# A change to a kernel

A Trainium2 kernel in raw Bass. Each change is traced through the code before it is run; then its result is given, and at the end why.

## The inputs

From the reference program:

~~~python
D_MODEL = 2048
BATCH = 1
SEQ = 512
DEPTH = 1
DEC_BATCH = 8
DEC_SEQ = 4
PAST_LEN = 4096
PAGE_SIZE = 128
D_RNN = D_MODEL // 2
RNN_HEADS = 8
RNN_HEAD_DIM = D_RNN // RNN_HEADS
RNN_CONV_W = 4
LRU_C = 8.0
D_CONV = D_MODEL // 2
CONV_W = 31
N_KEYS = 128
N_EXPERTS = N_KEYS * N_KEYS
PEER_HEADS = 8
PEER_TOPK = 16
D_KEY = 256
D_HALF = D_KEY // 2
PEER_BLOCK = 128
EPS = 1e-6
IN_COLS = 2 * D_RNN + 2 * D_CONV + 2 * D_MODEL
kernel_name = 'hawk_conformer_peer_hybrid_step'
_drawn_inputs = setup_inputs
def setup_inputs(seed: int = 0) -> dict:
    key = jax.random.key(seed)
    ks = jax.random.split(key, 32)
    nrm = jax.random.normal
    f32 = jnp.float32
    u_lam = jax.random.uniform(ks[10], (DEPTH, D_RNN), f32, 0.9, 0.999)
    sig_lam = u_lam ** (1.0 / LRU_C)
    lam = jnp.log(sig_lam) - jnp.log1p(-sig_lam)
    return {
        'x_prompt': nrm(ks[0], (BATCH, SEQ, D_MODEL), f32),
        'x_sample': nrm(ks[1], (DEC_BATCH, DEC_SEQ, D_MODEL), f32),
        'state_rnn_conv': nrm(ks[2], (DEPTH, DEC_BATCH, RNN_CONV_W - 1, D_RNN), f32),
        'state_rnn_h': 0.5 * nrm(ks[3], (DEPTH, DEC_BATCH, D_RNN), f32),
        'state_cm_conv': 0.5 * nrm(ks[4], (DEPTH, DEC_BATCH, CONV_W - 1, D_CONV), f32),
        'g_mix': 1.0 + 0.02 * nrm(ks[5], (DEPTH, D_MODEL), f32),
        'w_in': nrm(ks[6], (DEPTH, D_MODEL, IN_COLS), f32) * D_MODEL ** -0.5,
        'w_rconv': nrm(ks[7], (DEPTH, RNN_CONV_W, D_RNN), f32) * RNN_CONV_W ** -0.5,
        'b_rconv': 0.01 * nrm(ks[8], (DEPTH, D_RNN), f32),
        'w_r': nrm(ks[9], (DEPTH, RNN_HEADS, RNN_HEAD_DIM, RNN_HEAD_DIM), f32) * RNN_HEAD_DIM ** -0.5,
        'b_r': 0.01 * nrm(ks[11], (DEPTH, D_RNN), f32),
        'w_i': nrm(ks[12], (DEPTH, RNN_HEADS, RNN_HEAD_DIM, RNN_HEAD_DIM), f32) * RNN_HEAD_DIM ** -0.5,
        'b_i': 0.01 * nrm(ks[13], (DEPTH, D_RNN), f32),
        'lam': lam,
        'w_a': nrm(ks[14], (DEPTH, D_RNN, D_MODEL), f32) * D_RNN ** -0.5,
        'w_cconv': nrm(ks[15], (DEPTH, CONV_W, D_CONV), f32) * CONV_W ** -0.5,
        'b_cconv': 0.01 * nrm(ks[16], (DEPTH, D_CONV), f32),
        'ln_g': 1.0 + 0.02 * nrm(ks[17], (DEPTH, D_CONV), f32),
        'ln_b': 0.01 * nrm(ks[18], (DEPTH, D_CONV), f32),
        'w_b': nrm(ks[19], (DEPTH, D_CONV, D_MODEL), f32) * D_CONV ** -0.5,
        'w_out': nrm(ks[20], (DEPTH, D_MODEL, D_MODEL), f32) * D_MODEL ** -0.5,
        'g_ffn': 1.0 + 0.02 * nrm(ks[21], (DEPTH, D_MODEL), f32),
        'w_q': nrm(ks[22], (DEPTH, D_MODEL, PEER_HEADS * D_KEY), f32) * D_MODEL ** -0.5,
        'keys1': nrm(ks[23], (DEPTH, PEER_HEADS, N_KEYS, D_HALF), f32) * D_HALF ** -0.5,
        'keys2': nrm(ks[24], (DEPTH, PEER_HEADS, N_KEYS, D_HALF), f32) * D_HALF ** -0.5,
        'u_tab': nrm(ks[25], (DEPTH, N_EXPERTS, D_MODEL), f32) * D_MODEL ** -0.5,
        'v_tab': 0.25 * nrm(ks[26], (DEPTH, N_EXPERTS, D_MODEL), f32),
        'g_final': 1.0 + 0.02 * nrm(ks[27], (D_MODEL,), f32),
    }
def setup_inputs(seed=0):
    import zlib
    import numpy as np
    out = dict(_drawn_inputs(seed))
    spreads = {}
    factors = {'b_r': 21.518,
     'b_i': 8.0,
     'b_cconv': 4.781,
     'ln_g': 4.267,
     'ln_b': 7.125,
     'g_ffn': 3.164,
     'g_final': 7.938}
    for name, (base, spread) in spreads.items():
        noise = np.random.default_rng([zlib.crc32(name.encode()), seed]).standard_normal(out[name].shape)
        drawn = base * np.exp(spread * noise) if base else spread * noise
        out[name] = __import__('jax').numpy.asarray(drawn.astype(out[name].dtype))
    for name, factor in factors.items():
        out[name] = (out[name] * factor).astype(out[name].dtype)
    return out
~~~

## The kernel

This version passes the check below. Parts that the changes do not touch are left out, as marked.

~~~python
import concourse.bass as bass
from concourse import mybir
from contextlib import ExitStack
F32 = mybir.dt.float32
F32R = mybir.dt.float32r
I32 = mybir.dt.int32
U32 = mybir.dt.uint32
ALU = mybir.AluOpType
ACT = mybir.ActivationFunctionType
AX = mybir.AxisListType
P = 128
D = 2048
DC = D // P
CH = 1024
CC = CH // P
TP = 512
NB, NS = 8, 4
TS = NB * NS
# ... lines 19 to 29 left out
HEADS = 8
TOPK = 16
UNITS = 4 * HEADS + 2
SLOTS = 4
EPS = 1e-6
LRU_C = 8.0
LOW = -3.0e38
PAIR = ((0, 1), (2, 3))
NA, NBT = P + TS, 3 * P
COLS = (slice(NBT, T), slice(0, NBT))
WIDTH = (NA, NBT)
TILES = (slice(0, 2), slice(2, 5))
UNITS_A = HEADS + 2
UNITS_B = 3 * HEADS
ROWS_A = UNITS_A * TOPK
SLOTS_U, SLOTS_V = 3, 2
V_LAG = TOPK + 2
# ... lines 47 to 53 stand in the diff
PER_CHUNK = 20 + CW + 4
ARENA_AT = 16512
ARENA = 53072
KP = 8
PIECE = KP * P
R_WR, R_BR, R_BRG, R_BIG, R_LAM = 0, 4, 5, 6, 7
R_WC, R_BC, R_LNG, R_LNB, R_GM = 8, 39, 40, 41, 42
R_SRC, R_SH, R_N = 44, 68, 76
E_RCP, E_CCP, E_HP, E_RCS, E_CCS, E_HS, E_N = 0, 3, 33, 34, 58, 90, 98
def steps_branch(m):
    return 14 + 12 * m, 26 + 12 * m
def steps_out(j):
# ... lines 66 to 71 stand in the diff
    def mark(self, ins):
        ins.then_inc(self.sem, 1)
        self.n += 1
    def link(self, ins, alone=False):
        self.mark(ins)
        self.eng.wait_ge(self.sem, self.base + self.n)
        if alone:
            part(self.eng)
    def before(self, back):
        self.eng.wait_ge(self.sem, self.base + self.n + 1 - back)
    def enter(self, i, per):
        self.start, self.per = self.base + self.n, per
        self.base, self.n = i * per + self.start, 0
    def leave(self, trips):
        assert self.n == self.per, (self.n, self.per)
        self.base, self.n = self.start + trips * self.per, 0
def part(eng):
    eng.nop(nofuse=True)
def hybrid_step(nc, x_prompt, x_sample, state_rnn_conv, state_rnn_h, state_cm_conv, g_mix, w_in,
# ... lines 91 to 100 left out
    u_rows = u_tab.rearrange("l e d -> (l e) d")
    v_rows = v_tab.rearrange("l e d -> (l e) d")
    xs_rows = x_sample.rearrange("b s d -> (b s) d")
    xs_out = y_sample.rearrange("b s d -> (b s) d")
    with ExitStack() as ctx:
        def sb(name, n, dt=F32):
            return ctx.enter_context(nc.sbuf_tensor(name, [P, n], dt))
        def sem(name):
            return ctx.enter_context(nc.semaphore(name))
# ... lines 110 to 156 left out
        u_b = [region(at, D) for at in (o_w + 4 * PIECE, o_w + 6 * PIECE, o_u, 2 * D)]
        v_b = [region(at, D) for at in (o_u + D, o_u + 2 * D, 3 * D, o_2)]
        xfb = [region(at, D) for at in (o_w, o_w + 2 * PIECE, o_h)]
        xf = [xa[:, 0, :], xa[:, 1, :], xfb[0], xfb[1], xfb[2]]
# ... lines 161 to 163 left out
        def xn_tile(u):
            return xna[:, u >> 3, :] if u < UNITS_A else xnb[:, (u - UNITS_A) >> 3, :]
        def xnt(g, k):
            return xnta[:, k, :] if g == 0 else xntb[k // CC][:, k % CC, :]
        def scores(u):
            if HEADS <= u < UNITS_A:
                return sc_s[:, u - HEADS]
            t, h = (3, u) if u < HEADS else divmod(u - UNITS_A, HEADS)
# ... lines 172 to 176 left out
        diag = reg_k.rearrange("p (k m) -> p k m", m=P)
        rows = reg_d[:, 0:CH]
# ... lines 179 to 186 left out
        rg, th, t1, t2, cg = (cut(T) for _ in range(5))
# ... lines 188 to 200 left out
        w_all = cutm(UNITS * TOPK)
        idx_all = cutm(UNITS * TOPK).bitcast(I32)
# ... lines 203 to 206 left out
        ident = sel[:, 0, :]
# ... lines 208 to 210 left out
        sp_a, sp_b, sp_c, sp_d = (small[:, 16 + 8 * j:24 + 8 * j] for j in range(4))
        ssq, rstd, eps = small[:, 48:53], small[:, 56:61], small[:, 64:65]
        mask = small[:, 68:72]
        at2 = [0]
        def cutf(n, dt=None):
            at2[0] += n
            v = reg_g[:, at2[0] - n:at2[0]]
            return v if dt is None else v.bitcast(dt)
        eq = cutf(512)
        scur = eq[:, 0:256].rearrange("p (s k) -> p s k", s=2)
        swork, cwork = eq[:, 256:512].rearrange("p (s k) -> p s k", s=2), eq[:, 256:512]
        cand = cutf(256)
        top = cutf(32).rearrange("p (s k) -> p s k", s=2)
        topi = cutf(32, U32).rearrange("p (s k) -> p s k", s=2)
        topf = cutf(32).rearrange("p (s k) -> p s k", s=2)
        sv, si = cutf(16), cutf(16, U32)
# ... lines 227 to 233 stand in the diff
        assert at2[0] <= 1216
        ps = ctx.enter_context(nc.psum_tensor("ps", [P, 4, 1024], F32))
        halves = [ps[:, j, :].rearrange("p (a n) -> p a n", a=2)[:, :, 0:TH] for j in range(4)]
        def bank(b):
            return ps[:, b // 2, 512 * (b % 2):512 * (b % 2) + 512]
        acc = [ps[:, 2 * j:2 * j + 2, :].rearrange("p a n -> p (a n)") for j in range(2)]
        const_ready = sem("const_ready")
        rows_in, cm_in, keys_in = sem("rows_in"), sem("cm_in"), sem("keys_in")
        x_in = [sem(f"x_in{t}") for t in range(NT)]
        ssq_ready, rms_sqrt, xn_ready = sem("ssq_ready"), sem("rms_sqrt"), sem("xn_ready")
        stagedT, staged_read = sem("stagedT"), sem("staged_read")
        xT_done, xT_act, xT_dve = sem("xT_done"), sem("xT_act"), sem("xT_dve")
        exp_lam, lam_abs, lru_ready = sem("exp_lam"), sem("lam_abs"), sem("lru_ready")
        w_landed = [sem(f"w_landed{s}") for s in range(4)]
        hi_ready = [sem(f"hi_ready{s}") for s in range(4)]
        lo_ready = [sem(f"lo_ready{s}") for s in range(4)]
# ... lines 250 to 264 left out
        ga_done, gb_done, ba_done, bb_done = sem("ga_done"), sem("gb_done"), sem("ba_done"), sem("bb_done")
        sga_ready, sgb_ready = sem("sga_ready"), sem("sgb_ready")
        a_gated, merged_ready = sem("a_gated"), sem("merged_ready")
        out_done = sem("out_done")
        outT_ready = [sem(f"outT_ready{j}") for j in range(2)]
        outX_done = [sem(f"outX_done{j}") for j in range(2)]
        x1_ready = [sem(f"x1_ready{j}") for j in range(2)]
        gffn_in, gfin_in = sem("gffn_in"), sem("gfin_in")
        q_done = sem("q_done")
        qT_ready = [sem(f"qT_ready{j}") for j in range(2)]
        s_done = [sem(f"s_done{j}") for j in range(2)]
        s_read = [sem(f"s_read{j}") for j in range(2)]
        s4_read = [sem(f"s4_read{j}") for j in range(2)]
        sc_zero = sem("sc_zero")
        ua_landed = [sem(f"ua_landed{s}") for s in range(SLOTS_U)]
        va_landed = [sem(f"va_landed{s}") for s in range(SLOTS_V)]
# ... lines 281 to 288 stand in the diff
        out_p, out_a = sem("out_p"), sem("out_a")
        dve_step, pool_step = sem("dve_step"), sem("pool_step")
        pe_counts = [ca_done, cb_done, xr_done, yr_done, igate_done, ga_done, gb_done, ba_done, bb_done,
                     *outX_done, *s_done, *half_used, w_used, out_used, q_used]
        act_counts = [rg_ready, ig_ready, cg_ready, sga_ready, sga_ready, sgb_ready, sgb_ready,
                      *outT_ready, *qT_ready, *s_read]
        dve_counts = [glu_ready, ha_ready, xcv_ready, merged_ready, merged_ready, a_gated, a_gated, w_ready,
                      *x1_ready, *s4_read]
        x1_d = nc.dram_tensor("x1_kept", (P, 3 * D), F32, kind="Internal").ap()
        block = ctx.enter_context(nc.Block())
        @block.sync
        def _(sp):
            for t in range(NT - 1):
                sp.dma_start(xt[:, t, :], x_prompt[0, t * P:(t + 1) * P, :]).then_inc(x_in[t], 16)
            for g in range(4):
                sp.dma_start(xt[g * TS:(g + 1) * TS, NT - 1, :], xs_rows).then_inc(x_in[NT - 1], 16)
            for r, src in [(R_WR, w_rconv[0]), (R_BR, b_rconv), (R_BRG, b_r), (R_BIG, b_i), (R_LAM, lam),
# ... lines 306 to 308 left out
                sp.dma_start(rows[r:r + src.shape[0], :], src).then_inc(rows_in, 16)
            def piece(s, w, half, col, free):
                sp.wait_ge(*free)
                part(sp)
                cols = bass.ds(col, P) if not isinstance(col, int) else slice(col, col + P)
# ... lines 314 to 318 left out
            with sp.Fori(0, CC) as c:
# ... lines 320 to 328 left out
            def columns(w, col, ks, frees, s0=0):
                for n, free in enumerate(frees):
                    sp.wait_ge(*free)
                    part(sp)
                    cols = bass.ds(col, 2 * P) if not isinstance(col, int) else slice(col, col + 2 * P)
# ... lines 334 to 341 left out
            def branch_weights(g, freed):
                branch_pieces(0, g, freed)
                with sp.Fori(1, PAIRS) as i:
                    row, used = i * 2 + (DC * g + 1), i * 8 + 8 * PAIRS * g
                    branch_pieces(i, g, ((w_used, used), (ba_done, row), (w_used, used + 1), (bb_done, row)))
            def out_weights(g, between):
# ... lines 348 to 350 left out
                with sp.Fori(1, PAIRS) as i:
# ... lines 352 to 354 left out
            def query_weights(g):
# ... lines 356 to 358 left out
                with sp.Fori(1, HEADS) as i:
                    used = i * 3 + (3 * HEADS * g + 1)
                    columns(w_q_v, i * 2 * P, 0, ((q_used, used - 2), (q_used, used - 1), (q_used, used),
                                                  (q_done, i + (HEADS * g + 2))))
# ... lines 363 to 377 left out
            branch_weights(1, ((q_used, used - 2), (q_used, used - 1), (q_used, used), (q_done, HEADS + 2)))
# ... lines 379 to 382 left out
            sp.wait_ge(q_done, 2 * HEADS + 2)
            sp.wait_ge(x1_out, 16)
            kept = x1_d.rearrange("p (k t n) -> p k t n", t=3, n=P)
            for t in range(3):
                sp.dma_start(xfb[t].rearrange("p (k n) -> p k n", n=P), kept[:, :, t, :]).then_inc(x1_back, 16)
            sp.dma_start(gfin, g_final.partition_broadcast(P)).then_inc(gfin_in, 16)
            for n, (dst, t) in enumerate(((y_prompt[0, 3 * P:4 * P, :], 0), (xs_out, 1), (y_prompt[0, 0:P, :], 2),
# ... lines 390 to 394 left out
        def _(pool):
# ... lines 396 to 400 left out
            step.link(nc.gpsimd.affine_select(out=ident, in_=ident, compare_op=ALU.not_equal, fill=1.0,
                                              base=0, pattern=[[-1, P]], channel_multiplier=1))
            for g in range(4):
                q = slice(g * TS, (g + 1) * TS)
                step.link(nc.gpsimd.memset(mask[q, g:g + 1], 1.0))
                step.link(nc.gpsimd.tensor_copy(sel[q, 1, 0:TS], ident[q, q]))
# ... lines 407 to 416 left out
            def gather(rows_ap, slot, landed, idx, k):
                part(pool)
                pool.indirect_dma_start(out=slot, out_offset=None, in_=rows_ap,
                                        in_offset=bass.IndirectOffsetOnAxis(ap=idx[:, k:k + 1], axis=0)
                                        ).then_inc(landed, 16)
# ... lines 422 to 427 left out
            pool.wait_ge(xp_ready, 5)
            pool.dma_start(xa[:, 0, :], x_prompt[0, NBT:TP, :]).then_inc(x_again, 16)
            for g in range(4):
                pool.dma_start(xa[g * TS:(g + 1) * TS, 1, :], xs_rows).then_inc(x_again, 16)
            pool.wait_ge(silu_ready, 2 * CC)
            pool.wait_ge(exT_read, 1)
            for p in range(ROWS_A + V_AHEAD):
                if p < ROWS_A:
                    if p % TOPK == 0:
                        pool.wait_ge(routed, p // TOPK + 1)
                    if p >= SLOTS_U:
                        pool.wait_ge(dot_a, p - SLOTS_U + 1)
                    gather(u_rows, u_a[p % SLOTS_U], ua_landed[p % SLOTS_U], idx_all, p)
                v = p - V_AHEAD
                if v >= 0:
# ... lines 443 to 478 stand in the diff
                act.sem_inc(s, 1)
            def high(slots, use):
                for s in slots:
                    act.wait_ge(w_landed[s], use * 16 + 16)
                    nc.scalar.activation(whi[s], wraw[s], ACT.Copy).then_inc(hi_ready[s], 1)
            def sum_squares(t, x, n):
                act.wait_ge(ssq_ready, n * NT + t)
                nc.scalar.activation(junk, x[:, t, :], ACT.Square, accum_out=ssq[:, t:t + 1]).then_inc(ssq_ready, 1)
            def root(n, tiles=slice(0, NT)):
                act.wait_ge(ssq_ready, (2 * NT if n > 1 else 0) + tiles.stop)
                nc.scalar.activation(rstd[:, tiles], ssq[:, tiles], ACT.Sqrt, bias=eps, scale=1.0 / D).then_inc(rms_sqrt, 1)
            act.wait_ge(const_ready, 1)
            for t in range(NT):
                act.wait_ge(x_in[t], 64 if t == NT - 1 else 16)
                sum_squares(t, xt, 0)
            root(1)
            act.wait_ge(stagedT, 1)
            for b in range(2):
                last = nc.scalar.activation(par[:, 4 * b:4 * b + 4, :],
                                            ps[:, 2, 512 * b:512 * b + 4 * R_N].rearrange("p (c r) -> p c r", r=R_N),
                                            ACT.Copy)
            last.then_inc(staged_read, 1)
            act.wait_ge(staged_read, 1)
            for k in range(DC):
                act.wait_ge(xT_done, k + 1)
                nc.scalar.activation(xh[:, k, :], ps[:, k % 4, 0:T], ACT.Copy,
# ... lines 505 to 507 left out
            for n in range(2):
                act.wait_ge(stagedT, 2 + n)
                for b in range(2):
                    c = 4 * n + 2 * b
                    last = nc.scalar.activation(cmT[:, c:c + 2, :],
                                                ps[:, n, 512 * b:512 * b + 480].rearrange("p (c r) -> p c r", r=240),
                                                ACT.Copy)
                last.then_inc(staged_read, 1)
            for s in range(2):
                act.wait_ge(stagedT, 4 + s)
                nc.scalar.activation(keysT[:, s].rearrange("p h k -> p (h k)"), ps[:, 2 + s, :], ACT.Copy).then_inc(staged_read, 1)
# ... lines 519 to 523 left out
            def one(ap, c):
                return ap[:, c:c + 1] if isinstance(c, int) else ap[:, bass.ds(c, 1)]
            def channel_chunk(c, more):
# ... lines 527 to 529 left out
                nc.scalar.activation(xrpad[:, RW - 1:RW - 1 + TH], halves[0][:, 0, :], ACT.Copy)
                nc.scalar.activation(xrpad[:, RW - 1 + TH:RW - 1 + TP], halves[0][:, 1, 0:TP - TH], ACT.Copy)
                nc.scalar.activation(xr_s[:, :, RW - 1:RPAD],
                                     halves[0][:, 1, TP - TH:TH].rearrange("p (b s) -> p b s", s=NS), ACT.Copy)
                nc.scalar.activation(xr_s[:, :, 0:RW - 1],
                                     par[:, c, R_SRC:R_SH].rearrange("p (b j) -> p b j", j=RW - 1),
                                     ACT.Copy).then_inc(xr_padded, 1)
# ... lines 537 to 557 left out
            with act.Fori(0, CC - 1) as c:
# ... lines 559 to 590 left out
            nc.scalar.activation(rows_out[0:E_N, :], ps[0:E_N, 3, :], ACT.Copy).then_inc(exT_read, 1)
# ... lines 592 to 617 left out
            def widen(g, j, src):
                if g == 0:
                    nc.scalar.activation(blockT[j][:, 0:P], src[:, 0:P], ACT.Copy)
                    return nc.scalar.activation(
                        blockT[j][:, P:2 * P].rearrange("p (g t) -> p g t", g=4),
                        src[:, P:NA].unsqueeze(1).to_broadcast([P, 4, TS]), ACT.Copy)
                return nc.scalar.activation(blockT[j], src[:, 0:NBT], ACT.Copy)
# ... lines 625 to 642 left out
            def channels_out(g):
                for k in range(0, DC, 2):
                    act.wait_ge(xT_done, DC * (g + 1) + k + 1)
                    nc.scalar.activation(xnt(g, k), bank(4 + k % 4)[:, 0:WIDTH[g]], ACT.Copy).then_inc(xT_act, 1)
            def head(g, h):
                for j in range(2):
                    act.wait_ge(q_done, HEADS * g + h + 3)
                    act.wait_ge(s_done[j], HEADS * g + h + 1)
                    widen(g, j, bank(4 * (h % 2) + j)).then_inc(qT_ready[j], 1)
                for j in range(2):
                    act.wait_ge(s_done[j], HEADS * g + h + 2)
                    if g == 0:
                        nc.scalar.activation(xp[:, 2 * h + j, NBT:TP], bank(2 + j)[:, 0:P], ACT.Copy).then_inc(s_read[j], 1)
                    else:
                        nc.scalar.activation(xp[:, 2 * h + j, 0:NBT], bank(2 + j)[:, 0:NBT], ACT.Copy).then_inc(s_read[j], 1)
            def stage_scores(u):
                act.wait_ge(routed, u)
                if u < HEADS or u >= UNITS_A:
                    h = u if u < HEADS else HEADS + (u - UNITS_A) % HEADS
# ... lines 662 to 666 left out
                part(act)
                nc.scalar.activation(scur, scores(u), ACT.Copy).then_inc(staged_scores, 1)
            def exponents(u):
                act.wait_ge(top_ready, u + 1)
                nc.scalar.activation(ex16, sv, ACT.Exp, bias=nmax, accum_out=esum).then_inc(exp_ready, 1)
            def gelu_unit(u, dotted, n):
                act.wait_ge(dotted, n)
                act.wait_ge(w_ready, u + 1)
                nc.scalar.activation(gel, dots[u % 2], ACT.Gelu_apprx_tanh).then_inc(gelu_ready, 1)
            def expert_steps(first, end):
                for p in range(first, end):
                    u, k = divmod(p, TOPK)
                    if k == 0 and 0 < u <= UNITS_A:
                        gelu_unit(u - 1, dot_a, p)
                    if k == 3 and u < UNITS_A:
                        stage_scores(u + 1)
# ... lines 683 to 692 stand in the diff
            square_rows(0)
            channels_out(0)
            act.wait_ge(out_a, 16 * (6 + NB))
            head(0, 0)
            stage_scores(0)
            head(0, 1)
            exponents(0)
            for h in range(2, HEADS):
                head(0, h)
                expert_steps(*STEPS_Q[h])
            for i in range(PAIRS):
                first, end = steps_branch(i)
                expert_steps(first, first + 4)
                gates(1, i)
                expert_steps(first + 4, end)
            for j in range(DC):
                out_block(1, j)
                expert_steps(*steps_out(j))
            square_rows(1)
            channels_out(1)
            act.wait_ge(x1_out, 16)
            for h in range(HEADS):
                head(1, h)
                expert_steps(*steps_query(h))
            expert_steps(steps_query(HEADS)[0], ROWS_A + V_LAG)
            def final_squares(t):
                act.wait_ge(ssq_ready, 2 * NT + t)
# ... lines 720 to 727 stand in the diff
                gelu_unit(UNITS_A + u, dot_b, u * TOPK + (TOPK + SLOTS))
                if u == TIDY:
                    act.wait_ge(acc_read, 2 * HEADS + 2)
                    act.wait_ge(fold_read, 1)
# ... lines 732 to 739 stand in the diff
        @block.vector
        def _(dve):
            for s in dve_counts:
                dve.sem_inc(s, 1)
            dve.sem_inc(dot_b, SLOTS)
            dve.sem_inc(acc_read, 2)
            step = Steps(dve, dve_step)
            mark, link = step.mark, step.link
            stt, tt, ts_ = nc.vector.scalar_tensor_tensor, nc.vector.tensor_tensor, nc.vector.tensor_scalar
            dve.wait_ge(rms_sqrt, 1)
            link(nc.vector.reciprocal(rstd, rstd))
            for t in range(NT):
                ts_(xt[:, t, :], xt[:, t, :], rstd[:, t:t + 1], None, ALU.mult).then_inc(xn_ready, 1)
            for k in range(DC):
                dve.wait_ge(xT_act, k + 1)
                stt(out=xl[:, k, :], in0=ps[:, k % 4, 0:T],
# ... lines 756 to 759 left out
            stt(out=sp_a, in0=lam_c, scalar=-1.0, in1=lam_c, op0=ALU.mult, op1=ALU.max).then_inc(lam_abs, 1)
            dve.wait_ge(exp_lam, 1)
            link(ts_(sp_c, sp_b, 2.0, None, ALU.add))
# ... lines 763 to 766 left out
            for n in (15, 13, 11, 9, 7, 5, 3):
                link(stt(out=sp_d, in0=sp_d, scalar=1.0 / n, in1=sp_c, op0=ALU.add, op1=ALU.mult))
            link(stt(out=sp_d, in0=sp_d, scalar=1.0, in1=sp_b, op0=ALU.add, op1=ALU.mult))
            link(ts_(sp_a, lam_c, -1.0, 0.0, ALU.mult, ALU.max))
            link(stt(out=sp_d, in0=sp_d, scalar=2.0, in1=sp_a, op0=ALU.mult, op1=ALU.add))
# ... lines 772 to 784 left out
            def short_conv(c):
# ... lines 786 to 790 left out
                link(ts_(xcv[:, 0:n4], xrpad[:, 0:n4], par[:, c, R_WR:R_WR + 1], par[:, c, R_BR:R_BR + 1],
                         ALU.mult, ALU.add))
                for k in range(1, RW):
                    ins = stt(out=xcv[:, 0:n4], in0=xrpad[:, k:k + n4], scalar=par[:, c, R_WR + k:R_WR + k + 1],
                              in1=xcv[:, 0:n4], op0=ALU.mult, op1=ALU.add)
# ... lines 796 to 798 left out
            def recurrence_and_unit(c):
# ... lines 800 to 802 left out
                stt(out=t1, in0=t1, scalar=1.0, in1=th, op0=ALU.add, op1=ALU.mult).then_inc(beta2_ready, 1)
# ... lines 804 to 811 left out
                link(nc.vector.tensor_tensor_scan(out=hh, data0=aa, data1=bb, initial=0.0, op0=ALU.mult, op1=ALU.add))
# ... lines 813 to 831 left out
            def long_conv(c, prod, other, splits=()):
                def tap(k):
                    return par[:, c, R_WC + k:R_WC + k + 1]
                windows = bass.AP(glupad.tensor, gl_s.offset, [list(gl_s.ap[0]), [CPAD, NB], [1, NS], [1, CW]])
# ... lines 836 to 838 left out
                mark(ts_(even, glupad[:, 0:TP], tap(0), par[:, c, R_BC:R_BC + 1], ALU.mult, ALU.add))
                mark(ts_(odd, glupad[:, 1:1 + TP], tap(1), None, ALU.mult))
                mark(tt(products, windows, taps, ALU.mult))
                for k in range(2, CW):
                    run = odd if k % 2 else even
                    step.before(2)
                    mark(stt(out=run, in0=glupad[:, k:k + TP], scalar=tap(k), in1=run, op0=ALU.mult, op1=ALU.add))
                    if k == 2:
                        step.before(2)
                        mark(nc.vector.tensor_reduce(sums, products.rearrange("p b s k -> p (b s) k"), AX.X, ALU.add))
# ... lines 849 to 851 left out
                link(ts_(dc[:, c, TP:T], sums, par[:, c, R_BC:R_BC + 1], None, ALU.add))
                tt(even, even, odd, ALU.add).then_inc(dc_ready, 1)
            short_conv(0)
            recurrence_and_unit(0)
            with dve.Fori(0, CC - 2) as c:
# ... lines 857 to 866 left out
            tt(xp[:, :, COLS[0]], xh_f[:, :, COLS[0]], xl_f[:, :, COLS[0]], ALU.add).then_inc(xp_ready, 1)
            long_conv(CC - 1, reg_d[:, 0:TS * CW], acc31)
            def norm_center(g):
# ... lines 870 to 872 left out
                for c in range(CC):
                    tt(dc[:, c, COLS[g]], dc[:, c, COLS[g]], t1[:, COLS[g]], ALU.add).then_inc(centered, 1)
# ... lines 875 to 879 left out
            def merge(g, m):
# ... lines 881 to 888 left out
                tt(merged[g][:, m, :], ga_, gb_, ALU.add).then_inc(merged_ready, 1)
            norm_center(0)
            for q in range(4):
                k = slice(4 * q, 4 * q + 4)
                tt(xp[:, k, COLS[1]], xh_f[:, k, COLS[1]], xl_f[:, k, COLS[1]], ALU.add).then_inc(xp_ready, 1)
# ... lines 894 to 902 left out
            def add_rows(g, j):
                dve.wait_ge(outX_done[j % 2], CC * g + j // 2 + 2)
                if g == 0:
                    col = xa[:, :, j * P:(j + 1) * P]
                    tt(col, col, bank(2 + j % 2)[:, 0:2 * P].rearrange("p (t n) -> p t n", n=P),
                       ALU.add).then_inc(x1_ready[j % 2], 1)
                else:
                    tt(xp[:, j, 0:NBT], xp[:, j, 0:NBT], bank(2 + j % 2)[:, 0:NBT], ALU.add).then_inc(x1_ready[j % 2], 1)
            def normalise_rows(g):
# ... lines 912 to 914 left out
                for t in range(TILES[g].start, TILES[g].stop):
                    if g == 0:
                        stt(out=xna[:, t, :], in0=xa[:, t, :], scalar=rstd[:, t:t + 1], in1=gffn[0],
                            op0=ALU.mult, op1=ALU.mult).then_inc(xn_ready, 1)
                    else:
                        b = t - 2
                        stt(out=xnb[:, b, :].rearrange("p (k n) -> p k n", n=P), in0=xp[:, :, b * P:(b + 1) * P],
# ... lines 922 to 927 left out
            def fifth_tile(h):
                for j in range(2):
# ... lines 930 to 932 left out
                    stt(out=own, in0=bank(6 + j)[:, 0:P], scalar=mask[:, h // 2:h // 2 + 1], in1=own,
                        op0=ALU.mult, op1=ALU.add).then_inc(s4_read[j], 1)
# ... lines 935 to 941 left out
            def route(u):
# ... lines 943 to 946 left out
                link(tt(cand.rearrange("p (a b) -> p a b", a=TOPK),
                        top[:, 0, :].unsqueeze(2).to_broadcast([P, TOPK, TOPK]),
                        top[:, 1, :].unsqueeze(1).to_broadcast([P, TOPK, TOPK]), ALU.add))
# ... lines 950 to 959 left out
                link(nc.vector.tensor_reduce(ei.rearrange("p s k -> p (s k)"), eq3, AX.X, ALU.add))
                link(stt(out=idx_u[u % 2], in0=ei[:, 0, :], scalar=float(NK), in1=ei[:, 1, :],
                         op0=ALU.mult, op1=ALU.add))
                mark(nc.vector.tensor_copy(idx_all[:, u * TOPK:(u + 1) * TOPK], idx_u[u % 2]))
                dve.wait_ge(exp_ready, u + 1)
                link(nc.vector.reciprocal(ersum, esum))
                ts_(gate[u % 2], ex16, ersum, None, ALU.mult).then_inc(routed, 1)
            def expert_weights(u):
                dve.wait_ge(gelu_ready, u + 1)
                dve.wait_ge(routed, u + 1)
                tt(w_all[:, u * TOPK:(u + 1) * TOPK], gel, gate[u % 2], ALU.mult).then_inc(w_ready, 1)
            def dot_row(p):
                u, s = p // TOPK, p % SLOTS_U
                dve.wait_ge(ua_landed[s], 16 * (p // SLOTS_U + 1))
                stt(out=u_a[s], in0=u_a[s], scalar=1.0, in1=xn_tile(u), op0=ALU.mult, op1=ALU.mult,
                    accum_out=dots[u % 2][:, p % TOPK:p % TOPK + 1]).then_inc(dot_a, 1)
            def value_row(v):
                u, s = v // TOPK, v % SLOTS_V
                dve.wait_ge(va_landed[s], 16 * (v // SLOTS_V + 1))
                dve.wait_ge(w_ready, u + 2)
                if v:
                    dve.wait_ge(v_added, v)
                stt(out=xf[u >> 3], in0=v_a[s], scalar=w_all[:, v:v + 1], in1=xf[u >> 3],
                    op0=ALU.mult, op1=ALU.add).then_inc(v_added, 1)
            def expert_steps(first, end):
                for p in range(first, end):
                    u, k = divmod(p, TOPK)
                    if p < ROWS_A:
                        dot_row(p)
                    if k == 1 and 0 < u <= UNITS_A:
                        expert_weights(u - 1)
                    if k == 3 and u < UNITS_A:
# ... lines 992 to 1015 left out
            merge(1, DC - 2)
            merge(1, DC - 1)
            dve.wait_ge(xb_again, 16 * 3)
            for j in range(DC):
                expert_steps(*steps_out(j))
                add_rows(1, j)
            normalise_rows(1)
            channels_out(1)
            for h in range(HEADS):
                expert_steps(*steps_query(h))
            expert_steps(steps_query(HEADS)[0], ROWS_A + V_LAG)
            dve.wait_ge(fold_done, 1)
            nc.vector.tensor_copy(xf[1][0:TS, :], acc[1][0:TS, :]).then_inc(fold_read, 1)
            def dot(u, k):
                s = k % SLOTS
                dve.wait_ge(ub_landed[s], u * (16 * TOPK // SLOTS) + 16 * (k // SLOTS + 1))
# ... lines 1032 to 1038 stand in the diff
            def normalised(tiles, n):
                dve.wait_ge(rms_sqrt, n)
                link(nc.vector.reciprocal(rstd[:, tiles], rstd[:, tiles]))
                for t in range(tiles.start, tiles.stop):
                    stt(out=xf[t], in0=xf[t], scalar=rstd[:, t:t + 1], in1=gfin,
                        op0=ALU.mult, op1=ALU.mult).then_inc(y_ready, 1)
            dve.wait_ge(x1_back, 48)
            dve.wait_ge(gfin_in, 16)
# ... lines 1047 to 1061 stand in the diff
            for s in pe_counts:
                pe.sem_inc(s, 1)
            pe.sem_inc(v_used, TOPK)
            pe.sem_inc(out_done, 2)
            pe.sem_inc(q_done, 2)
            mm, tr = nc.tensor.matmul, nc.tensor.transpose
            pe.wait_ge(const_ready, 1)
            pe.wait_ge(rows_in, 16 * 12)
            for c in range(CC):
                o = 512 * (c // 4) + R_N * (c % 4)
                last = tr(ps[:, 2, o:o + R_N], rows[0:R_N, c * P:(c + 1) * P], ident[0:R_N, 0:R_N])
            last.then_inc(stagedT, 1)
            def tokens_to_channels_all():
                pe.wait_ge(xn_ready, NT)
                for k in range(DC):
                    if k >= 4:
# ... lines 1078 to 1080 left out
                    for t in range(NT - 1):
                        tr(ps[:, k % 4, t * P:(t + 1) * P], xt[:, t, k * P:(k + 1) * P], ident)
                    tr(ps[:, k % 4, TP:T], xt[0:TS, NT - 1, k * P:(k + 1) * P],
                       ident[0:TS, 0:TS]).then_inc(xT_done, 1)
                pe.wait_ge(xT_act, DC)
                pe.wait_ge(xT_dve, DC)
            def tokens_to_channels(g):
                pe.wait_ge(xn_ready, NT + TILES[g].stop)
                for k in range(DC):
                    if k >= 4:
                        pe.wait_ge(xT_dve if k % 2 else xT_act, DC + CC * g + (k - 4) // 2 + 1)
                    if g == 0:
                        tr(bank(4 + k % 4)[:, 0:P], xna[:, 0, k * P:(k + 1) * P], ident)
                        last = tr(bank(4 + k % 4)[:, P:NA], xna[0:TS, 1, k * P:(k + 1) * P], ident[0:TS, 0:TS])
                    else:
                        for t in range(3):
                            last = tr(bank(4 + k % 4)[:, t * P:(t + 1) * P], xnb[:, t, k * P:(k + 1) * P], ident)
                    last.then_inc(xT_done, 1)
# ... lines 1099 to 1102 left out
            for n in range(2):
                for c in range(4):
                    for a in range(2):
                        o = 512 * (c // 2) + 240 * (c % 2) + 120 * a
                        last = tr(ps[:, n, o:o + 120], cmrows[0:120, a, (4 * n + c) * P:(4 * n + c + 1) * P],
                                  ident[0:120, 0:120])
                last.then_inc(stagedT, 1)
            pe.wait_ge(keys_in, 32)
            for s in range(2):
                for h in range(HEADS):
                    last = tr(ps[:, 2 + s, h * P:(h + 1) * P], krows[:, s, h, :], ident)
                last.then_inc(stagedT, 1)
            pe.wait_ge(staged_read, 2)
            def product3(j, pair, n, ready=None):
                for half, s in enumerate(PAIR[pair]):
                    pe.wait_ge(lo_ready[s], n + 1)
                    for q in range(KP):
# ... lines 1120 to 1123 left out
                        for a in range(2):
                            h = slice(a * TH, (a + 1) * TH)
                            mm(halves[j][:, a, :], hi, xh[:, k, h], start=(k == 0), stop=False)
                            mm(halves[j][:, a, :], hi, xl[:, k, h], start=False, stop=False)
                            last = mm(halves[j][:, a, :], lo, xh[:, k, h], start=False, stop=(k == DC - 1))
                    if half == 0:
                        last.then_inc(half_used[pair], 1)
                return last
            def product_pair(outs, s0, pieces, use, g, rhs, used, ready=None):
                n_k = 4 * pieces
                for s in range(s0, s0 + pieces):
                    pe.wait_ge(w_landed[s], use * 16 + 16)
                    for q in range(4):
# ... lines 1137 to 1139 left out
                        for n in range(2):
                            last = mm(outs[n][:, 0:WIDTH[g]], wide[s][:, q, n * P:(n + 1) * P], rhs(k),
                                      start=(k == 0), stop=(k == n_k - 1))
                    if s < s0 + pieces - 1:
                        last.then_inc(used, 1)
                return last
            xc_s = xcv[:, TP + RW - 1:TP + RW - 1 + NB * RPAD].rearrange("p (b j) -> p b j", j=RPAD)[:, :, 0:NS]
            with pe.Fori(0, CC) as c:
# ... lines 1148 to 1156 left out
                for s, (read, done) in enumerate(((xr_padded, rgate_done), (yg_ready, igate_done))):
                    pe.wait_ge(read, c + 1)
                    mm(ps[:, s, 0:TP], gw[:, s, :], xcv[:, 0:TP], start=True, stop=True)
                    mm(ps[:, s, TP:T].rearrange("p (b s) -> p b s", s=NS), gw[:, s, :], xc_s,
# ... lines 1161 to 1192 left out
            def norm_mean(g):
                for c in range(CC):
                    last = mm(bank(3)[:, 0:WIDTH[g]], ones, dc[:, c, COLS[g]], start=(c == 0), stop=(c == CC - 1))
                last.then_inc(mean_done, 1)
            def norm_squares(g):
                sqb = (th, t2)
                for c in range(CC):
                    pe.wait_ge(sq_ready, g * CC + c + 1)
                    last = mm(bank(3)[:, 0:WIDTH[g]], ones, sqb[c % 2][:, COLS[g]], start=(c == 0), stop=(c == CC - 1))
                    last.then_inc(sq_used, 1)
# ... lines 1203 to 1210 left out
            for c in range(CC):
                last = tr(ps[0:E_N, 3, c * P:(c + 1) * P], ex[:, c, :], ident)
            last.then_inc(exT_done, 1)
# ... lines 1214 to 1235 left out
            with pe.Fori(3, PAIRS) as i:
                branch_pair(0, i)
            def back_to_tokens(g, j):
                pe.wait_ge(outT_ready[j % 2], CC * g + j // 2 + 2)
                pe.wait_ge(x1_ready[j % 2], CC * g + j // 2 + 1)
                for t in range(2 + g):
                    last = tr(bank(2 + j % 2)[:, t * P:(t + 1) * P], blockT[j % 2][:, t * P:(t + 1) * P], ident)
                last.then_inc(outX_done[j % 2], 1)
            def score(g, h, j):
# ... lines 1245 to 1247 left out
                for t in range(2 + g):
                    out = bank(6 + j)[:, 0:P] if g == 0 and t == 1 else bank(2 + j)[:, t * P:(t + 1) * P]
                    last = mm(out, blockT[j][:, t * P:(t + 1) * P], keysT[:, j, h, :], start=True, stop=True)
                last.then_inc(s_done[j], 1)
            def second_half(g):
# ... lines 1253 to 1266 left out
                for h in range(HEADS):
# ... lines 1268 to 1271 left out
                    product_pair((bank(n), bank(n + 1)), 0, 4, USES_CC + USES_G * g + 4 * PAIRS + h, g,
                                 xnt_of(g), q_used).then_inc(q_done, 1)
                    if h:
                        score(g, h - 1, 0)
                        score(g, h - 1, 1)
                score(g, HEADS - 1, 0)
                score(g, HEADS - 1, 1)
                for j in range(2):
                    pe.wait_ge(s4_read[j], HEADS + 1)
                    pe.wait_ge(s_read[j], HEADS * (g + 1) + 1)
                    pe.wait_ge(qT_ready[j], HEADS * (g + 1) + 1)
            second_half(0)
            pe.wait_ge(xp_ready, 5)
            with pe.Fori(0, DC // 2) as i:
                branch_pair(1, i)
            second_half(1)
            pe.wait_ge(v_added, ROWS_A)
            for b in range(4):
                last = mm(acc[1][0:TS, b * 512:(b + 1) * 512], sel[:, 1, 0:TS], xf[1][:, b * 512:(b + 1) * 512],
# ... lines 1291 to 1308 stand in the diff
_OUTS = [(1, TP, D), (NB, NS, D), (1, 1, RW - 1, CH), (1, 1, CH), (1, 1, CW - 1, CH),
         (1, NB, RW - 1, CH), (1, NB, CH), (1, NB, CW - 1, CH)]
def kernel(**inputs):
    import numpy as _np
    import concourse.bacc as _bacc
    from concourse.bass_utils import run_bass_kernel_spmd as _run
    nc = _bacc.Bacc("TRN2", target_bir_lowering=False, num_devices=1)
    arrays, args = {}, []
    for name in _INS:
        a = _np.ascontiguousarray(inputs[name])
        arrays[f"in_{name}_dram"] = a
        args.append(nc.dram_tensor(f"in_{name}_dram", a.shape, mybir.dt.from_np(a.dtype), kind="ExternalInput").ap())
    for i, shape in enumerate(_OUTS):
        args.append(nc.dram_tensor(f"out_{i}_dram", shape, F32, kind="ExternalOutput").ap())
    hybrid_step(nc, *args)
    r = _run(nc, [arrays], core_ids=[0])
    return tuple(r.results[0][f"out_{i}_dram"] for i in range(len(_OUTS)))
~~~

## The check

Each version is built for the chip and then run in the instruction-level simulator with its race detector on. The run must end, and the outputs must be finite and agree with the reference within bounds. A version can fail by a data race, a semaphore race, a deadlock, NaN or inf, wrong values, a read of memory that it has not written, or a refusal by the build. The simulator fills memory that was never written with NaN and refuses most reads of bytes that still belong to an earlier tile.

## Change 1, to the kernel above

~~~diff
--- before.py
+++ after.py
@@ -47,7 +47,8 @@
 V_AHEAD = V_LAG + 1
 TIDY = 19
 STEPS_Q = {2: (0, 0), 3: (0, 4), 4: (4, 8), 5: (8, 10), 6: (10, 12), 7: (12, 14)}
-LEAD = 2
+LEAD = 1
+SHARED = tuple(k for k in range(TOPK) if k % 3 == 2)
 USES_CC = 2 * CC
 USES_G = 3 * DC // 2 + DC // 2 + HEADS
 PAIRS = DC // 2
@@ -66,6 +67,7 @@
     return 110 + 2 * j, 112 + 2 * j
 def steps_query(h):
     return 142 + 4 * h, 146 + 4 * h
+PE_ROWS = (tuple(range(TOPK)), tuple(k for k in range(TOPK) if k not in SHARED))
 class Steps:
     def __init__(self, eng, sem):
         self.eng, self.sem, self.base, self.n = eng, sem, 0, 0
@@ -227,7 +229,6 @@
         ab = cutf(32, U32).rearrange("p (s k) -> p s k", s=2)
         abf, ei = cutf(32), cutf(32).rearrange("p (s k) -> p s k", s=2)
         idx_u = [cutf(16, I32) for _ in range(2)]
-        idx_v = [cutf(16, I32) for _ in range(2)]
         dots = [cutf(16) for _ in range(2)]
         gate = [cutf(16) for _ in range(2)]
         gel, ex16, nmax, esum, ersum = cutf(16), cutf(16), cutf(1), cutf(1), cutf(1)
@@ -281,8 +282,9 @@
         ub_landed = [sem(f"ub_landed{s}") for s in range(SLOTS)]
         vb_landed = [sem(f"vb_landed{s}") for s in range(SLOTS)]
         dot_a, v_added, fold_done, fold_read = sem("dot_a"), sem("v_added"), sem("fold_done"), sem("fold_read")
+        end_added = sem("end_added")
         staged_scores, top_ready, exp_ready = sem("staged_scores"), sem("top_ready"), sem("exp_ready")
-        routed, idx_copied = sem("routed"), sem("idx_copied")
+        routed = sem("routed")
         dot_b, gelu_ready, w_ready = sem("dot_b"), sem("gelu_ready"), sem("w_ready")
         diag_ready, v_used, acc_read = sem("diag_ready"), sem("v_used"), sem("acc_read")
         y_ready = sem("y_ready")
@@ -443,36 +445,32 @@
                     if v >= SLOTS_V:
                         pool.wait_ge(v_added, v - SLOTS_V + 1)
                     gather(v_rows, v_a[v % SLOTS_V], va_landed[v % SLOTS_V], idx_all, v)
-            def u_row(u, parity, k):
-                s = k % SLOTS
+            def u_row(u, k):
+                s, e = k % SLOTS, ROWS_A + u * TOPK + k
                 pool.wait_ge(dot_b, u * TOPK + (k + 1))
-                gather(u_rows, u_b[s], ub_landed[s], idx_u[parity], k)
-            def v_row(v, parity, k):
-                s = k % SLOTS
-                pool.wait_ge(v_used, v * TOPK + (k - SLOTS + 1 + TOPK))
-                gather(v_rows, v_b[s], vb_landed[s], idx_v[parity], k)
-            def v_indices(v, parity):
-                nc.gpsimd.tensor_copy(idx_v[parity], idx_all[:, bass.ds(v * TOPK + ROWS_A, TOPK)]).then_inc(idx_copied, 1)
-                pool.wait_ge(idx_copied, v + 1)
+                gather(u_rows, u_b[s], ub_landed[s], idx_all, e)
+            def v_row(v, k):
+                s, e = k % SLOTS, ROWS_A + v * TOPK + k
+                if v < UNITS_B - 1 or k < SLOTS:
+                    pool.wait_ge(v_used, v * TOPK + (k - SLOTS + 1 + TOPK))
+                else:
+                    shared = sum(1 for n in SHARED if n <= k - SLOTS)
+                    pool.wait_ge(v_used, v * TOPK + (k - SLOTS + 1 - shared + TOPK))
+                    pool.wait_ge(end_added, shared)
+                gather(v_rows, v_b[s], vb_landed[s], idx_all, e)
             pool.wait_ge(dot_a, ROWS_A)
-            for u in range(LEAD):
+            pool.wait_ge(routed, UNITS_A + 1)
+            for k in range(TOPK):
+                u_row(0, k)
+            pool.wait_ge(v_added, ROWS_A)
+            pool.wait_ge(q_done, 2 * HEADS + 2)
+            for u in range(1, UNITS_B):
                 pool.wait_ge(routed, UNITS_A + u + 1)
                 for k in range(TOPK):
-                    u_row(u, u, k)
-            pool.wait_ge(v_added, ROWS_A)
-            pool.wait_ge(q_done, 2 * HEADS + 2)
-            with pool.Fori(0, (UNITS_B - LEAD) // 2) as i:
-                for n in range(2):
-                    u = i * 2 + (LEAD + n)
-                    pool.wait_ge(routed, u + (UNITS_A + 1))
-                    v_indices(i * 2 + n, n)
-                    for k in range(TOPK):
-                        u_row(u, n, k)
-                        v_row(i * 2 + n, n, k)
-            for v in range(UNITS_B - LEAD, UNITS_B):
-                v_indices(v, v % 2)
-                for k in range(TOPK):
-                    v_row(v, v % 2, k)
+                    u_row(u, k)
+                    v_row(u - 1, k)
+            for k in range(TOPK):
+                v_row(UNITS_B - 1, k)
         @block.scalar
         def _(act):
             for s in act_counts:
@@ -683,10 +681,10 @@
                         exponents(u + 1)
             def diagonals(v):
                 act.wait_ge(w_ready, UNITS_A + v + 2)
-                for k in range(TOPK):
-                    act.wait_ge(v_used, v * TOPK + (k + 1))
+                for n, k in enumerate(PE_ROWS[v == UNITS_B - 1]):
+                    act.wait_ge(v_used, v * TOPK + (n + 1))
                     part(act)
-                    nc.scalar.activation(diag[:, k, :], ident, ACT.Copy,
+                    nc.scalar.activation(diag[:, n, :], ident, ACT.Copy,
                                          scale=w_all[:, ROWS_A + v * TOPK + k:ROWS_A + v * TOPK + k + 1]).then_inc(diag_ready, 1)
             for j in range(DC):
                 out_block(0, j)
@@ -720,8 +718,6 @@
                 nc.scalar.activation(xp[:, :, 0:P], xf[t].rearrange("p (k n) -> p k n", n=P), ACT.Square,
                                      accum_out=ssq[:, t:t + 1]).then_inc(ssq_ready, 1)
             for u in range(UNITS_B):
-                if u >= LEAD:
-                    diagonals(u - LEAD)
                 if u < UNITS_B - 1:
                     stage_scores(UNITS_A + u + 1)
                     exponents(UNITS_A + u + 1)
@@ -732,8 +728,7 @@
                     for t in range(NT - 1):
                         final_squares(t)
                     root(4, slice(0, NT - 1))
-            diagonals(UNITS_B - 2)
-            diagonals(UNITS_B - 1)
+                diagonals(u)
             act.wait_ge(acc_read, UNITS_B + 2)
             final_squares(NT - 1)
             root(5, slice(NT - 1, NT))
@@ -1032,7 +1027,7 @@
                 stt(out=u_b[s], in0=u_b[s], scalar=1.0, in1=xn_tile(UNITS_A + u), op0=ALU.mult,
                     op1=ALU.mult, accum_out=dots[u % 2][:, k:k + 1]).then_inc(dot_b, 1)
             def add_unit(v):
-                dve.wait_ge(v_used, v * TOPK + 2 * TOPK)
+                dve.wait_ge(v_used, v * TOPK + TOPK + len(PE_ROWS[v == UNITS_B - 1]))
                 dve.wait_ge(acc_read, v + 2)
                 tile_v = xfb[v >> 3]
                 tt(tile_v, tile_v, acc[v % 2], ALU.add).then_inc(acc_read, 1)
@@ -1047,15 +1042,28 @@
             for u in range(UNITS_B):
                 for k in range(TOPK):
                     dot(u, k)
+                    if k == 1 and u:
+                        expert_weights(UNITS_A + u - 1)
                     if k == 3 and u < UNITS_B - 1:
                         route(UNITS_A + u + 1)
-                expert_weights(UNITS_A + u)
-                if u >= LEAD:
-                    add_unit(u - LEAD)
+                    if k == 5 and u > LEAD:
+                        add_unit(u - LEAD - 1)
                 if u == TIDY + 1:
                     normalised(slice(0, NT - 1), 4)
-            for v in range(UNITS_B - LEAD, UNITS_B):
-                add_unit(v)
+            last = UNITS_B - 1
+            expert_weights(UNITS_A + last)
+            add_unit(last - 1)
+            dve.wait_ge(acc_read, last + 2)
+            dve.wait_ge(w_ready, UNITS_A + UNITS_B + 1)
+            for n, k in enumerate(SHARED):
+                s, e = k % SLOTS, ROWS_A + last * TOPK + k
+                dve.wait_ge(vb_landed[s], last * (16 * TOPK // SLOTS) + 16 * (k // SLOTS + 1))
+                if n:
+                    dve.wait_ge(end_added, n)
+                stt(out=xfb[2], in0=v_b[s], scalar=w_all[:, e:e + 1], in1=xfb[2],
+                    op0=ALU.mult, op1=ALU.add).then_inc(end_added, 1)
+            dve.wait_ge(end_added, len(SHARED))
+            add_unit(last)
             normalised(slice(NT - 1, NT), 5)
         @block.tensor
         def _(pe):
@@ -1291,18 +1299,21 @@
                           start=True, stop=True)
             last.then_inc(fold_done, 1)
             pe.wait_ge(fold_read, 1)
-            with pe.Fori(0, UNITS_B // 2) as i:
+            def value_rows(v, n, rows):
+                pe.wait_ge(acc_read, v + 1)
+                for m, k in enumerate(rows):
+                    s = k % SLOTS
+                    pe.wait_ge(diag_ready, v * TOPK + (m + 1))
+                    pe.wait_ge(vb_landed[s], v * (16 * TOPK // SLOTS) + 16 * (k // SLOTS + 1))
+                    for b in range(4):
+                        last = mm(acc[n][:, b * 512:(b + 1) * 512], diag[:, m, :],
+                                  v_b[s][:, b * 512:(b + 1) * 512], start=(m == 0), stop=(m == len(rows) - 1))
+                    last.then_inc(v_used, 1)
+            with pe.Fori(0, UNITS_B // 2 - 1) as i:
                 for n in range(2):
-                    v = i * 2 + n
-                    pe.wait_ge(acc_read, v + 1)
-                    for k in range(TOPK):
-                        s = k % SLOTS
-                        pe.wait_ge(diag_ready, v * TOPK + (k + 1))
-                        pe.wait_ge(vb_landed[s], v * (16 * TOPK // SLOTS) + 16 * (k // SLOTS + 1))
-                        for b in range(4):
-                            last = mm(acc[n][:, b * 512:(b + 1) * 512], diag[:, k, :],
-                                      v_b[s][:, b * 512:(b + 1) * 512], start=(k == 0), stop=(k == TOPK - 1))
-                        last.then_inc(v_used, 1)
+                    value_rows(i * 2 + n, n, PE_ROWS[0])
+            value_rows(UNITS_B - 2, 0, PE_ROWS[0])
+            value_rows(UNITS_B - 1, 1, PE_ROWS[1])
 _INS = ['x_prompt', 'x_sample', 'state_rnn_conv', 'state_rnn_h', 'state_cm_conv', 'g_mix', 'w_in',
         'w_rconv', 'b_rconv', 'w_r', 'b_r', 'w_i', 'b_i', 'lam', 'w_a', 'w_cconv', 'b_cconv', 'ln_g',
         'ln_b', 'w_b', 'w_out', 'g_ffn', 'w_q', 'keys1', 'keys2', 'u_tab', 'v_tab', 'g_final']
~~~

### Trace

1. The diff, hunk by hunk.
 - `LEAD` goes 2 to 1; `SHARED` = k in 0..15 with k % 3 == 2 = (2, 5, 8, 11, 14), five rows.
 - `PE_ROWS` = (16 rows, 11 rows).
 - `idx_v` tiles and `idx_copied` go; `end_added` comes.
 - Pool: u and v gathers read `idx_all` directly, the loop is unrolled, v trails u by one unit.
 - ACT: `diagonals(u)` now ends each trip of the unit loop; its slot index is n, not k.
 - DVE: `expert_weights` at k == 1 of the next unit, `add_unit(u - 2)` at k == 5, and a tail that adds the five SHARED rows into `xfb[2]`.
 - PE: last unit peeled, 11 rows.

2. Names. `SHARED` uses `TOPK`, defined earlier; inside a module-level generator, `TOPK` is global. `PE_ROWS` has `k not in SHARED`, also global. `e = ROWS_A + u*TOPK + k` peaks at 160 + 383 = 543, and `idx_all` has UNITS*TOPK = 34*16 = 544 columns. `route` writes `idx_all[:, u*TOPK:...]` for global unit u, so unit UNITS_A+u starts at 160+16u. Columns match.

3. Is `idx_all` written before the Pool reads it? `mark(nc.vector.tensor_copy(idx_all...))` increments only `dve_step`; then `link(reciprocal)` waits for `self.base + self.n`, which counts the copy too; then `ts_(gate).then_inc(routed, 1)`. The copy has finished before `routed` rises. Pool waits `routed >= UNITS_A+u+1` before unit u. The A phase uses the same order. For v, the u wait for the same unit came earlier on the same queue. Closed.

4. Pool u gathers. `u_row(u, k)` waits `dot_b >= 16u + k + 1`; DVE seeds `dot_b` by SLOTS = 4. For u=0, k=0: needs 1, seed 4. k=4: needs 5, the first dot into slot 0 done. Right. `gelu_unit(UNITS_A + u, dot_b, 16u + 20)`: all 16 dots of u plus seed. Right.

 For u = 0 all 16 rows are gathered before `v_added >= ROWS_A`. The u_b regions lie at o_w+4·PIECE, o_w+6·PIECE, o_u and 2·D. Before, two units went here, so one fewer is no new access. The later u rows come after the same waits. Dots of u=0 need DVE to be in the B loop, which follows `x1_back` and `gfin_in`; `x1_back` comes from SP after `q_done`. Old code had 32 rows needing dots 0..27 in the same place, but the old order did not block `v_added`. Neither does the new one: `v_added` comes from DVE earlier in order, before the dots.

5. v gathers. Waits `v_used >= 16v + k - 3 + 16`; PE seeds `v_used` by 16. v=0, k=0..3: need 13..16, satisfied by the seed. v=0, k=4: 17, the first use. v=1, k=0: 16+13 = 29 = 16+13 uses, row 12 of unit 0 (slot 0) done. Right. v=23, k=0: 368+13 = 381; total before v=23 is 16+23·16 = 384, so rows up to 12 of unit 22. Right.
 Last unit k=4: predecessor row 0 of slot 0. SHARED members <= 0: 0. Wait 16·23+1+16 = 385: one PE row (row 0) of v=23. Right. k=6: predecessor 2, which DVE reads. shared=1; v_used 368+3-1+16 = 386: rows 0,1; `end_added >= 1`: row 2. Right. k=15: predecessor 11, shared=4 (2,5,8,11); v_used 368+12-4+16 = 392: 8 rows, 0,1,3,4,6,7,9,10. Right. `end_added >= 0` for k=4,5 is trivial.
 First use of v_b regions: guarded by `v_added` and `q_done`, which stay ahead of v_row(0, 0).

6. Landed counts. Slot s in unit v receives 4 gathers, 64 each; wait `v*64 + 16*(k//4+1)`. Both consumers of the last unit use the same formula. Can a later gather into a slot add to the same semaphore before the earlier landed? The later gather waits for the earlier row's consumer, which waited for it. Single in flight per slot. Closed.

7. ACT diagonals. `act.wait_ge(w_ready, UNITS_A + v + 2)`: `w_ready` seeded 1, unit index 10+v done gives 10+v+2. At `diagonals(u)` ACT waits for `expert_weights(10+u)`, which DVE executes at k == 1 of unit u+1, after dots 0 and 1 of u+1. Those need u rows of u+1, which need `routed` 10+u+2, meaning `route(10+u+1)` on DVE at k==3 of unit u. That route needs `staged_scores` and `top_ready`/`exp_ready` from ACT for unit u+1, issued at the start of ACT trip u, after `diagonals(u-1)`. Is there a cycle?

8. Trip u on ACT: stage_scores(10+u+1), exponents, gelu_unit(u), diagonals(u). DVE trip u: dots 0,1; expert_weights(u-1); dots 2,3; route(u+1); dots 4,5; add_unit(u-2); dots 6..15.
 - `stage_scores(U)` waits `routed >= U`, U = 10+u+1, so route(10+u) done: DVE trip u-1. Fine.
 - ACT diagonals(u-1) runs before stage_scores for u+1. It waits for `v_used >= 16(u-1)+n+1`: the seed of 16 makes this PE's use of `diag` slot n in unit u-2. PE for u-2 needs vb of unit u-2, gathered on Pool in loop trip u-1 (v_row(u-2) beside u_row(u-1)), and `acc_read >= (u-2)+1`.
 - With `acc_read` seeded 2, PE unit v waits for add_unit(v-2) (values 2 + (v-1)). For v = u-2 this is add_unit(u-4), DVE trip u-2 at k 5. DVE reaches trip u-1 only past it.
 - Pool: trip u-1 interleaves u_row(u-1, k), v_row(u-2, k). u_row(u-1, k) waits `dot_b` 16(u-1)+k+1, i.e. dot k-4 of u-1, or the end of u-2.
 - v_row(u-2, k) waits PE's use of row k-4 of u-2, which needs diag of u-2, made in ACT trip u-2 after `expert_weights(u-2)` on DVE trip u-1 k==1.
 That weight step needs dots 0, 1 of trip u-1: u_row(u-1, 0) and (u-1, 1) on Pool, with v_row(u-2, 0) between. v_row(u-2, 0) needs PE's row 12 of u-3, whose diagonals came earlier. Rows k ≤ 3 of u-2 are free of its own diagonals. By then u rows 0..3 have been issued; at k=4, u_row(u-1,4) needs dot 0, then v_row(u-2,4) needs PE row 0.

9. At DVE trip u-1: dots 0,1, weights(u-2), which waits `gelu_ready` from ACT trip u-2 and `routed`. gelu needs only dots of u-2. Then ACT diagonals(u-2) proceeds and ACT goes to trip u-1: stage_scores(u), exponents waiting `top_ready` from DVE route at k==3. Diagonals(u-2) all sixteen need PE to have finished u-3. PE u-3 needs v rows of u-3, which Pool issued in trip u-2, before trip u-1. PE u-3 also needs acc_read from add_unit(u-5), trip u-3. Good. DVE k==3: route(u) needs dots 2, 3 done and ACT's staged scores. Then k==5: dot 5 needs u_row(u-1, 5), after v_row(u-2, 4), which needs PE row 0 of u-2: needs diag (ACT done), vb row 0, and `acc_read` from add_unit(u-4), trip u-2. add_unit(u-3) at trip u-1 k 5 waits PE finishing u-3: fine. No cycle.

10. First trip: u=0 has no weights before; ACT diagonals(0) waits for DVE trip 1 k 1: u_row(1,0), needs `routed` UNITS_A+2, route(11) in trip 0 k 3, ACT trip 0 stage before. Closed. Trip 1, k 5: `u > LEAD` false. u=2: add_unit(0).

11. `gel`, `dots`, `gate`, `ex16` reuse with the delayed weights. gelu(u) writes `gel` after waiting `w_ready >= U+1`, that is weights U-1 done. `gate[U%2]`: route(U+1) at k 3 of trip u writes gate[(U+1)%2], last read by weights(U-1) at k 1 of trip u. On the same DVE queue, is the read complete? The intervening links put finished work between; in route, links precede the gate write. In the A phase the same pattern, k==1 then k==3, is used. `dots[u%2]`: dot(u,0) writes dots[u%2], last read by gelu(u-2); DVE waited `gelu_ready` of u-2 at weights in trip u-1. Closed. `weights` waits `routed >= u+1`: true. `w_ready` feeding `gelu_unit` alters nothing in order.

12. TIDY: ACT at u=19 waits `acc_read >= 18` = 16 adds, add_unit(15), DVE trip 17. Then final_squares for tiles 0–3; normalised(slice(0,4), 4) in DVE trip 20. Adds 0..15 touch xfb[0], xfb[1], tiles 2, 3. ACT's squares precede diagonals(19); DVE trip 20 k 1 needs weights only from gelu. Closed. `xp` as the squares' scratch could overlap `diag` (reg_k): the regions of xp and `diag` are distinct names already alive together before.

13. The tail. `expert_weights(33)`, `add_unit(22)`: v_used 22·16+32 = 384, PE through 22. acc_read ≥ 24 required before. Then wait `acc_read >= last+2` = 25: 23 adds done (0..22). `w_ready >= 10+24+1 = 35`: 34 units plus seed. xfb[2] serialised by `end_added`. add_unit(23): v_used ≥ 368+16+11 = 395 = 16+368+11. Exact. xfb[23>>3=2]. `ssq` for the last tile waits `acc_read >= 26`. Good.
 Deadlock in the tail? Pool trip: v_row(23,k) in order k 0..15. DVE row 2 needs landed k=2, issued. But before it, add_unit(22) needs PE through 22, whose v rows are gathered in Pool trip 23. Done earlier. diagonals(23): n 0..10, needs v_used 368+n+1, PE through 22. PE row 1 of the 11... ordering of rows matches.

14. Last-unit diag wait: PE `diag_ready >= 23*16 + m+1`; ACT makes 23·16 + 11. `diag_ready` unseeded as before. ACT writes `diag[:, n]` and PE reads `diag[:, m]`. Same n. PSUM: acc[1] for v=23, acc[0] for 22, four banks each; first `start` waits `acc_read >= 24` = add_unit(21). Correct: 21 used acc[1]. PE's Fori(0,11) covers 0..21.

15. `diagonals` starting with `PE_ROWS[v == UNITS_B-1]` indexes by bool, legal. `add_unit` in the tail waits `acc_read >= 25`, seed. DVE's name `last` in the block shadows nothing seen; `value_rows` sets a local `last`. Pool unrolling adds instructions: 24·16·2 gathers with static offsets; the Trainium skill states no limit on count. The wait values stay below 600. Semaphore count is unchanged: `idx_copied` out, `end_added` in.

16. Removed loop waits: `idx_copied` guarded `idx_v`, both gone. Does `idx_all` get overwritten? Each unit has its own columns. A race of `w_all`: ACT reads unit columns after `w_ready`; DVE writes other columns. The STT scalar read in the tail is fenced by the `w_ready` wait.

17. Weighing. Counts agree at first, middle and last trips, and no cycle appears. The riskiest new access is DVE's read of `v_b[s]` beside Pool's refill of the slot; `pool.wait_ge(end_added, shared)` closes it. Writes of `xfb[2]` are closed by `acc_read` 25 and `end_added` 5. A small residue remains in left-out lines around `route` and regions. A pass is forecast.

Verdict before the run: it passes the check (chance of passing: 82 in 100).

### Result

The version passed the check. It also gave the right result on a Trainium2 chip.

## Why change 1 passed

A near version failed with a data race:

~~~text
RaceCondition: Single-core race (core 0)
WRITE(region45_94) without proper synchronization with prior op READ(region45_94) which is PE instruction #7528, but this WRITE is only synchronized with PE instructions through #7520.
Prior Instruction I-17307 :  PE Matmult out=[dt.float32@ps_set+1536:[[4096, 128], [1, 512]]] in=[dt.float32@region35_84_set+1536:[[2048, 128], [1, 512]], dt.float32@region45_94_set+1536:[[2048, 128], [1, 128]]] start_tensor_calc=False stop_tensor_calc=False tile_size=(128, 128) tile_position=(0, 0)  update:S[v_used]++1
[cut]
~~~

From that version to this one:

~~~diff
--- before.py
+++ after.py
@@ -685,5 +685,5 @@
                     act.wait_ge(v_used, v * TOPK + (n + 1))
                     part(act)
-                    nc.scalar.activation(diag[:, k, :], ident, ACT.Copy,
+                    nc.scalar.activation(diag[:, n, :], ident, ACT.Copy,
                                          scale=w_all[:, ROWS_A + v * TOPK + k:ROWS_A + v * TOPK + k + 1]).then_inc(diag_ready, 1)
             for j in range(DC):
@@ -1307,5 +1307,5 @@
                     pe.wait_ge(vb_landed[s], v * (16 * TOPK // SLOTS) + 16 * (k // SLOTS + 1))
                     for b in range(4):
-                        last = mm(acc[n][:, b * 512:(b + 1) * 512], diag[:, k, :],
+                        last = mm(acc[n][:, b * 512:(b + 1) * 512], diag[:, m, :],
                                   v_b[s][:, b * 512:(b + 1) * 512], start=(m == 0), stop=(m == len(rows) - 1))
                     last.then_inc(v_used, 1)
~~~

The riskiest spot is reuse of the sixteen `diag` slots when the last unit drops to eleven rows. ACT writes `diag[:, n, :]` after `act.wait_ge(v_used, v * TOPK + (n + 1))`. `v_used` starts at TOPK, so for v = 23 the wait 368+n+1 means that unit 22's row n has finished. Unit 22 multiplied that row from slot n, so the wait covers exactly the slot overwritten. PE reads the same index, `diag[:, m, :]`, after `diag_ready`.

The near version indexed by k while the wait still counted n. In unit 23, k = 12 has n = 8. The wait is then 377, which covers unit 22 only through row 8, while slot 12 is read by its row 12 (count 381). The message's prior read is `region45_94_set+1536`, and 1536/128 = slot 12. Its output lies in the `acc[0]` half, which an even unit uses, so the pair is likely unit 22's row 12 and the ACT write for k = 12 (the writer is not named). The old kernel was safe because every unit had sixteen rows, so k and n agreed.

The rule comes from the code and the message: where only a completion count orders the write, that count must cover the last reader of the slot being written. Elsewhere `add_unit`'s 395 and `end_added` close the tail.

The trace in hindsight. The forecast was right. Steps 8 and 14 decided it: the wait gives PE's use of "slot n in unit u-2", and ACT and PE share the index.

False: step 1, "PE: last unit peeled": the last two units are peeled. Step 13, "diagonals(23): n 0..10, needs v_used 368+n+1, PE through 22": the largest value is 379, minus the seed 363 rows, so only rows 0 to 10 of unit 22. Step 15, "The wait values stay below 600": `vb_landed` is awaited up to 23·64+64 = 1536, and `ub_landed` likewise. Step 7, "`top_ready`/`exp_ready` from ACT": ACT's `exponents` waits for `top_ready`, which comes from DVE's route, as step 9 says; of the two only `exp_ready` comes from ACT. Step 9, "gelu needs only dots of u-2": `gelu_unit` also has `act.wait_ge(w_ready, u + 1)`, so it needs the weights of the unit before, which DVE makes one trip earlier; no cycle follows.

Step 12's scratch claim rested on left-out region lines; the run settles that doubt and the one about `route`.

To carry over. When some iterations of a ring-buffered loop are dropped, check that the slot written and the slot read use the same index and that the count in the reuse wait covers the last reader of that slot, especially where the short unit follows a full one.
